# A change to a kernel

A Trainium2 kernel in raw Bass. Each change is traced through the code before it is run; then its result is given, and at the end why.

## The inputs

From the reference program:

~~~python
D_MODEL = 2048
BATCH = 1
SEQ = 512
DEPTH = 2
D_MIX = D_MODEL
MLA_HEADS = 6
QK_NOPE = 128
QK_ROPE = 64
QK_HEAD = QK_NOPE + QK_ROPE
V_HEAD = 128
Q_LORA = 512
KV_LORA = 256
MLA_WIDTH = MLA_HEADS * V_HEAD
ROPE_THETA = 10000.0
Q_BLOCK = 128
CONV_WIDTH = 512
CONV_K = 31
SSD_HEADS = 12
SSD_HEAD_DIM = 64
SSD_WIDTH = SSD_HEADS * SSD_HEAD_DIM
SSD_GROUPS = 2
SSD_STATE = 128
SSD_CONV_K = 4
SSD_CHUNK = 128
SSD_XBC = SSD_WIDTH + 2 * SSD_GROUPS * SSD_STATE
NORM_EPS = 1e-6
LN_EPS = 1e-5
IN_SPLITS = (Q_LORA, KV_LORA, QK_ROPE, MLA_WIDTH,
             2 * CONV_WIDTH, CONV_WIDTH,
             SSD_WIDTH, SSD_XBC, SSD_HEADS)
D_IN_PROJ = sum(IN_SPLITS)
kernel_name = 'hybrid_mla_conformer_ssd_parallel'
_drawn_inputs = setup_inputs
def setup_inputs(seed: int = 0) -> dict:
    key = jax.random.key(seed)
    ks = jax.random.split(key, 24)
    f32 = jnp.float32
    def nrm(k, shape, fan_in):
        return jax.random.normal(k, shape, f32) * (fan_in ** -0.5)
    def gain(k, shape):
        return 1.0 + 0.02 * jax.random.normal(k, shape, f32)
    def small(k, shape):
        return 0.02 * jax.random.normal(k, shape, f32)
    dt0 = jnp.exp(jax.random.uniform(ks[17], (DEPTH, SSD_HEADS), f32, math.log(1e-3), math.log(1e-1)))
    return {
        'x': jax.random.normal(ks[0], (BATCH, SEQ, D_MODEL), f32),
        'norm_g': gain(ks[1], (DEPTH, D_MODEL)),
        'w_in': nrm(ks[2], (DEPTH, D_MODEL, D_IN_PROJ), D_MODEL),
        'q_a_norm': gain(ks[3], (DEPTH, Q_LORA)),
        'w_q_b': nrm(ks[4], (DEPTH, Q_LORA, MLA_HEADS * QK_HEAD), Q_LORA),
        'kv_a_norm': gain(ks[5], (DEPTH, KV_LORA)),
        'w_kv_b': nrm(ks[6], (DEPTH, KV_LORA, MLA_HEADS * (QK_NOPE + V_HEAD)), KV_LORA),
        'q_norm': gain(ks[7], (DEPTH, QK_HEAD)),
        'k_norm': gain(ks[8], (DEPTH, QK_HEAD)),
        'conv_dw_w': nrm(ks[9], (DEPTH, CONV_K, CONV_WIDTH), CONV_K),
        'conv_dw_b': small(ks[10], (DEPTH, CONV_WIDTH)),
        'conv_ln_g': gain(ks[11], (DEPTH, CONV_WIDTH)),
        'conv_ln_b': small(ks[12], (DEPTH, CONV_WIDTH)),
        'conv_pw_w': nrm(ks[13], (DEPTH, CONV_WIDTH, CONV_WIDTH), CONV_WIDTH),
        'ssd_conv_w': nrm(ks[14], (DEPTH, SSD_CONV_K, SSD_XBC), SSD_CONV_K),
        'ssd_conv_b': small(ks[15], (DEPTH, SSD_XBC)),
        'ssd_dt_bias': dt0 + jnp.log(-jnp.expm1(-dt0)),
        'ssd_A_log': jnp.log(jax.random.uniform(ks[18], (DEPTH, SSD_HEADS), f32, 1.0, 16.0)),
        'ssd_D': gain(ks[19], (DEPTH, SSD_HEADS)),
        'ssd_norm_g': gain(ks[20], (DEPTH, SSD_WIDTH)),
        'w_out': nrm(ks[21], (DEPTH, D_MIX, D_MODEL), D_MIX),
    }
def setup_inputs(seed=0):
    import zlib
    import numpy as np
    out = dict(_drawn_inputs(seed))
    spreads = {}
    factors = {'q_a_norm': 8.0,
     'kv_a_norm': 8.0,
     'q_norm': 8.0,
     'k_norm': 8.0,
     'conv_dw_b': 6.513,
     'conv_ln_g': 8.0,
     'conv_ln_b': 8.0,
     'ssd_conv_b': 2.691,
     'ssd_D': 7.408,
     'ssd_norm_g': 3.996}
    for name, (base, spread) in spreads.items():
        noise = np.random.default_rng([zlib.crc32(name.encode()), seed]).standard_normal(out[name].shape)
        drawn = base * np.exp(spread * noise) if base else spread * noise
        out[name] = __import__('jax').numpy.asarray(drawn.astype(out[name].dtype))
    for name, factor in factors.items():
        out[name] = (out[name] * factor).astype(out[name].dtype)
    return out
~~~

## The kernel

This version passes the check below. Parts that the changes do not touch are left out, as marked.

~~~python
from contextlib import ExitStack
import math
import numpy as np
import concourse.bass as bass
from concourse import mybir
F32 = mybir.dt.float32
F32R = mybir.dt.float32r
ALU = mybir.AluOpType
ACT = mybir.ActivationFunctionType
AX_X = mybir.AxisListType.X
P = 128
D_MODEL, SEQ, DEPTH = 2048, 512, 2
HEADS, NOPE, ROPE, VDIM = 6, 128, 64, 128
QK_HEAD = NOPE + ROPE
Q_LORA, KV_LORA = 512, 256
CONV_WIDTH, CONV_K = 512, 31
SSD_HEADS, SSD_P, SSD_N, SSD_K = 12, 64, 128, 4
SSD_WIDTH = SSD_HEADS * SSD_P
NORM_EPS, LN_EPS = 1e-6, 1e-5
ROPE_THETA = 10000.0
KX = D_MODEL // P
NT = SEQ // P
GH = SSD_HEADS // 2
SCALE = 1.0 / math.sqrt(QK_HEAD)
_OFF = dict(zip(("cq", "ckv", "kpe", "gmla", "uconv", "gconv", "z", "xbc", "dt"),
# ... lines 26 to 40 left out
TILES = tiles_in()
XBC_CHANNELS = [3 * g + i if i < 3 else 6 + 2 * (i - 3) + g for g in range(2) for i in range(5)]
def hooks():
    h = {}
    def put(u, *task):
        h.setdefault(u, []).append(task)
    put(0, "rx")
    put(8, "cq_sum")
    put(12, "ckv_sum")
    put(13, "v", 0)
    put(14, "v", 1)
    put(15, "kd_turn")
    put(17, "acs")
    put(19, "acs_turn")
    for p in range(3):
        put(16 + 4 * p, "proj", p)
        put(18 + 4 * p, "head_sum", p)
    for u in range(28, 54):
        put(u, "attend", u - 28)
    for s in range(8):
        put(54 + 2 * s, "ssd_a", s)
        put(56 + 2 * s, "ssd_b", s)
    for u in range(56, 70, 2):
        h[u].sort(reverse=True)
    put(71, "ln_mean")
    put(74, "ln_var")
    for f in range(4):
        put(77 + f, "pw", f)
    return h
def steps():
    s, units, hk = [], [], hooks()
    def unit(*what):
        units.append(what)
        return len(units) - 1
    for j in range(len(TILES)):
        for half in range(2):
            s.append(("in", (j, half), [unit("in", j, half)]))
            for name, *args in hk.get(2 * j + half, []):
                own = []
                if name == "v":
                    own = [unit("v", args[0])]
                if name == "proj":
                    own = [unit("qn", args[0]), unit("qrkn", args[0])]
                if name == "pw":
                    own = [unit("pw", args[0])]
                s.append((name, tuple(args), own))
    s.append(("ssd_sum", (), []))
    for f in range(KX):
        for half in range(2):
            s.append(("out", (f, half), [unit("out", f, half)]))
    return s, units
STEPS, UNITS = steps()
def finished_in_attention(j):
    return TILES[j][0] == "xbc" and j <= 25
def tile_columns(j):
    return sum(n for _, n in TILES[j][2])
def unit_width(what):
    if what[0] == "in":
        return 8 * tile_columns(what[1])
    return {"v": 2 * 3 * VDIM, "qn": 1024, "qrkn": 1024, "pw": 4 * P, "out": 1024}[what[0]]
WIDTHS = [unit_width(w) for w in UNITS]
STARTS = np.cumsum([0] + [P * w for w in WIDTHS]).tolist()
NU = len(UNITS)
TILE_UNIT = [UNITS.index(("in", j, 1)) for j in range(len(TILES))] + [UNITS.index(("out", f, 1)) for f in range(KX)]
STAGE, RING = 2, 3
assert NU % STAGE == 0 and NU % RING == 0
PARAM_COLS = {}
# ... lines 108 to 113 left out
NPAR = _at
ACT_CHAIN, DVE_CHAIN = 32, 358
NCONST = 2 * SEQ + 3 * P
class Signal:
    def __init__(self, nc, ctx, name, per_layer, credit=0):
        self.name, self.per_layer, self.credit, self.made = name, per_layer, credit, 0
        self.sem = ctx.enter_context(nc.semaphore(name))
    def at(self, layer, n):
        return layer * self.per_layer + (self.credit + n)
    def next(self, layer):
        self.made += 1
        return self.at(layer, self.made)
def hybrid_kernel(nc, x, weights, params, consts, out, acs_rows):
    ctx = ExitStack()
    with ctx:
# ... lines 129 to 131 left out
        def region(size):
            at = used[0]
            used[0] += size + (-size) % 32
            assert used[0] <= nc.sbuf_usable_end, used[0]
            return at
        def sb(name, shape, dt=F32, at=None):
            size = 4 * int(np.prod(shape[1:]))
            return nc.alloc_sbuf_tensor_at(name, shape, dt, offset=region(size) if at is None else at)
        def ps(name):
            return ctx.enter_context(nc.psum_tensor(name, [P, SEQ], F32))
        hhi = sb("hhi", [P, KX, SEQ], F32R)
        hlo = sb("hlo", [P, KX, SEQ], F32R)
        at_xg = region(4 * KX * SEQ)
        xg = sb("xg", [P, KX, SEQ], F32, at_xg)
# ... lines 146 to 150 left out
        cos, sin = const[:, 0:SEQ], const[:, SEQ:2 * SEQ]
# ... lines 152 to 158 left out
        rcq = sb("rcq", [P, SEQ])
        rckv = sb("rckv", [P, SEQ])
        temp = sb("temp", [P, SEQ])
        temp2 = sb("temp2", [P, SEQ])
# ... lines 163 to 167 left out
        PADC = CONV_K - 1
# ... lines 169 to 182 left out
        QK = [[qk[p][:, i, :] for i in range(6)] for p in range(2)]
# ... lines 184 to 188 left out
        kr2 = sb("kr2", [P, SEQ])
        sqkp = sb("sqkp", [P, SEQ])
        e0 = region(8192)
        sqh = sb("sqh", [P, 4, SEQ], F32, e0)
# ... lines 193 to 201 left out
        sqz, csum = kr2, sqkp
# ... lines 203 to 208 left out
        S = [ps("S0"), ps("S1")]
        T = [ps("T0"), ps("T1")]
        M, O = ps("M"), ps("O")
        def par(name, i=0, n=1):
            at = PARAM_COLS[name][0] + i
            return pv[:, at:at + n]
        def sig(name, per_layer, credit=0):
            return Signal(nc, ctx, name, per_layer, credit)
        first_set, first_sq, first_added, pool_go = (ctx.enter_context(nc.semaphore(n))
# ... lines 218 to 228 left out
        unit_used = sig("unit_used", NU, credit=RING)
# ... lines 230 to 233 left out
        h_hi = sig("h_hi", 2 * KX)
        h_lo = sig("h_lo", 2 * KX)
# ... lines 236 to 263 left out
        head_sum = sig("head_sum", 12)
# ... lines 265 to 292 left out
        pw_taken = sig("pw_taken", 4)
        ssd_sq = sig("ssd_sq", 1)
        ssd_sum = sig("ssd_sum", 1)
        ssd_r = sig("ssd_r", 1)
        branch_ready = sig("branch_ready", 6)
# ... lines 298 to 320 left out
        def _(pool):
            pool.sem_inc(x_free.sem, 1)
            def go():
                pool.sem_inc(pool_go, 1)
            for i in range(8):
                pool.wait_ge(unit_used.sem, unit_used.at(0, 1 + i))
                go()
                pool.dma_start(out[:, 2 * i * SEQ:(2 * i + 2) * SEQ],
                               x[:, 2 * i * SEQ:(2 * i + 2) * SEQ]).then_inc(out_copied.sem, 16)
                pool.wait_ge(out_copied.sem, 16 * (i + 1))
            with pool.Fori(0, DEPTH) as layer:
                for name, args, own in STEPS:
# ... lines 333 to 337 left out
                    if name == "ssd_a":
# ... lines 339 to 346 left out
                        pool.dma_start(acsb[:, :, :].rearrange("p h l -> p (h l)"),
                                                      rows.to_broadcast([P, GH * P])).then_inc(acsb_loaded.sem, 16)
                    if name == "out" and args[1] == 0:
                        f = args[0]
                        if f == 0:
                            pool.wait_ge(ssd_taken.sem, ssd_taken.at(layer, 8))
                        if f >= 2:
                            pool.wait_ge(acc_taken.sem, acc_taken.at(layer, len(TILES) + f - 1))
                        go()
                        pool.dma_start(xr[f % 2][:, :], out[:, f * SEQ:(f + 1) * SEQ]).then_inc(res_loaded[f % 2].sem, 16)
                        if f >= 1:
                            pool.wait_ge(x_ready.sem, x_ready.at(layer, f))
                            go()
                            pool.dma_start(out[:, (f - 1) * SEQ:f * SEQ], xg[:, f - 1, :]).then_inc(x_stored.sem, 16)
                pool.wait_ge(x_ready.sem, x_ready.at(layer, KX))
                go()
                pool.dma_start(out[:, (KX - 1) * SEQ:KX * SEQ], xg[:, KX - 1, :]).then_inc(x_stored.sem, 16)
                pool.wait_ge(x_stored.sem, x_stored.at(layer, 16 * KX))
                pool.sem_inc(x_free.sem, 1)
        @block.tensor
        def _(pe):
            def three(out, a, b, c, d, start, stop):
                nc.tensor.matmul(out, a, c, start=start, stop=False)
                nc.tensor.matmul(out, a, d, start=False, stop=False)
                return nc.tensor.matmul(out, b, c, start=False, stop=stop)
            def full(out, a, b, start=True, stop=True):
                return nc.tensor.matmul(out, a, b, start=start, stop=stop)
            def w(u, at, n):
                return whi[u % RING][:, at:at + n], wlo[u % RING][:, at:at + n]
            pe.sem_inc(unit_used.sem, RING)
            pe.wait_ge(const_loaded.sem, 16)
            with pe.Fori(0, DEPTH) as layer:
                def total(signal, parts, bank):
                    last = None
                    for i, part in enumerate(parts):
                        last = full(bank[:, :], ones[:, :], part, i == 0, i == len(parts) - 1)
                    last.then_inc(signal.sem, 1)
                for name, args, own in STEPS:
                    for u in own:
                        pe.wait_ge(lo_done.sem, lo_done.at(layer, u + 1))
                    if name == "in":
# ... lines 388 to 391 left out
                        for k8 in range(8):
                            k = 8 * half + k8
                            if j == 0:
                                pe.wait_ge(h_lo.sem, h_lo.at(layer, k + 1))
                            last = three(acc[j % 2][0:m, :], *w(u, k8 * m, m), hhi[:, k, :], hlo[:, k, :],
                                         k == 0, k == KX - 1)
                        last.then_inc(unit_used.sem, 1)
                    elif name == "rx":
                        pe.wait_ge(sqx_ready.sem, sqx_ready.at(layer, 0))
# ... lines 401 to 425 left out
                    elif name == "v":
# ... lines 427 to 430 left out
                        for t in range(NT):
# ... lines 432 to 438 left out
                            if t < NT - 1:
                                last.then_inc(v_done.sem, 1)
                        last.then_inc(unit_used.sem, 1)
                    elif name == "proj":
                        p = args[0]
# ... lines 444 to 448 left out
                        for i in range(5):
# ... lines 450 to 460 left out
                            if i < 4:
                                last.then_inc(proj_done.sem, 1)
                        last.then_inc(unit_used.sem, 2)
                    elif name == "head_sum":
                        p = args[0]
                        pe.wait_ge(sq_ready.sem, sq_ready.at(layer, p + 1))
                        for i in range(4):
                            full((S + T)[i][:, :], ones[:, :], sqh[:, i, :]).then_inc(head_sum.sem, 1)
                    elif name == "attend":
                        n = args[0]
                        if n < 24:
# ... lines 472 to 479 left out
                            full(S[n % 2][:, 0:width], QK[p][h][:, q], QK[p][3 + h][:, 0:width], True, False)
                            full(S[n % 2][:, 0:width], QK[p][2][r, q], QK[p][5][r, 0:width], False, True).then_inc(scores_done.sem, 1)
                        if 1 <= n <= 24:
                            m = n - 1
# ... lines 484 to 538 left out
                    elif name == "pw":
                        f, u = args[0], own[0]
                        bank = [O, M][f % 2]
                        if f == 0:
                            pe.wait_ge(o_taken.sem, o_taken.at(layer, 24))
                            pe.wait_ge(conv_r.sem, conv_r.at(layer, 1))
                        if f >= 2:
                            pe.wait_ge(pw_taken.sem, pw_taken.at(layer, f - 1))
                        for k in range(4):
                            pe.wait_ge(pw_lo.sem, pw_lo.at(layer, k + 1))
                            last = three(bank[:, :], *w(u, k * P, P), pwhi[:, k, :], pwlo[:, k, :], k == 0, k == 3)
                        last.then_inc(unit_used.sem, 1)
                    elif name == "ssd_sum":
                        pe.wait_ge(ssd_sq.sem, ssd_sq.at(layer, 1))
                        pe.wait_ge(pw_taken.sem, pw_taken.at(layer, 4))
                        total(ssd_sum, [sqz[:, :]], M)
                    elif name == "out":
                        f, half = args
                        u, a = own[0], acc[(f + 1) % 2]
                        if half == 0:
                            pe.wait_ge(acc_taken.sem, acc_taken.at(layer, len(TILES) + f - 1))
                        for k8 in range(8):
                            i = 8 * half + k8
                            k = i
                            if f == 0:
                                pe.wait_ge(h_lo.sem, h_lo.at(layer, KX + i + 1))
                            last = three(a[:, :], *w(u, k8 * P, P), hhi[:, k, :], hlo[:, k, :], i == 0, i == KX - 1)
                        last.then_inc(unit_used.sem, 1)
        @block.scalar
        def _(act):
            act.wait_ge(const_loaded.sem, 16)
            for i in range(4):
                act.wait_ge(x_loaded[i].sem, 16)
                for k in range(4 * i, 4 * i + 4):
                    t = [temp, temp2][k % 2]
                    if k >= 2:
                        act.wait_ge(first_added, k - 1)
                    nc.scalar.activation(t[:, :], xg[:, k, :], ACT.Square).then_inc(first_sq, 1)
            with act.Fori(0, DEPTH) as layer:
                def a(signal, out, in_, func, **more):
                    signal = signal or act_chain
                    nc.scalar.activation(out, in_, func, **more).then_inc(signal.sem, 1)
                    act.wait_ge(signal.sem, signal.next(layer))
                def split(u):
                    if u >= NU:
                        return
                    act.wait_ge(stage_loaded[u % STAGE].sem, stage_loaded[u % STAGE].at(layer, 16 * (u // STAGE + 1)))
                    act.wait_ge(unit_used.sem, unit_used.at(layer, u - RING + 1))
                    w = WIDTHS[u]
                    nc.scalar.activation(whi[u % RING][:, 0:w], stage[u % STAGE][:, 0:w], ACT.Copy).then_inc(hi_done.sem, 1)
                def rsqrt(signal, out, total, n, eps, turn=None):
                    a(None, out, total, ACT.Ln, scale=1.0 / n, bias=eps_col[0:out.shape[0], eps:eps + 1])
                    a(signal, out, out, ACT.Exp, scale=-0.5)
# ... lines 592 to 596 left out
                for k in range(KX):
                    nc.scalar.activation(hhi[:, k, :], xg[:, k, :], ACT.Identity, scale=par("norm_g", k)).then_inc(h_hi.sem, 1)
                tanhs = [0]
                def tanh(scale=1.0, src=None):
                    tanhs[0] += 1
                    act.wait_ge(tanh_in.sem, tanh_in.at(layer, tanhs[0]))
                    a(tanh_done, temp2[:, :], temp[:, :] if src is None else src, ACT.Tanh, scale=scale)
                for name, args, own in STEPS:
                    for u in own:
                        split(u + RING)
                    if name == "in" and args[1] == 1:
                        kind, i, _ = TILES[args[0]]
                        if kind in ("cq", "ckv"):
                            act.wait_ge(acc_taken.sem, acc_taken.at(layer, args[0] + 1))
                            hi, g = (cqhi, "qa") if kind == "cq" else (ckvhi, "kva")
                            nc.scalar.activation(hi[:, i, :], temp[:, :], ACT.Identity, scale=par(g, i)).then_inc(cq_hi.sem, 1)
                        if kind == "kpe":
                            act.wait_ge(kr_half.sem, kr_half.at(layer, 1))
# ... lines 615 to 617 left out
                        if kind == "xbc":
                            ch = XBC_CHANNELS[i]
                            act.wait_ge(acc_taken.sem, acc_taken.at(layer, args[0] + 1))
                            nc.scalar.activation(xb[i // 5][:, i % 5, :], raw[:, 3:3 + SEQ], ACT.Identity,
                                                 scale=par("scw", SSD_K * ch + 3),
                                                 bias=par("scb", ch)).then_inc(tap3_done.sem, 1)
                            if not finished_in_attention(args[0]):
                                tanh(1.0, xb[i // 5][:, i % 5, :])
# ... lines 626 to 645 left out
                    elif name == "v":
                        hf = args[0]
                        for t in range(NT):
                            if t < NT - 1:
                                act.wait_ge(v_done.sem, v_done.at(layer, (NT - 1) * hf + t + 1))
                            else:
                                act.wait_ge(unit_used.sem, unit_used.at(layer, own[0] + 1))
                            nc.scalar.activation(value[:, t, 384 * hf:384 * hf + 384], (S + T)[t][:, 0:384],
                                                            ACT.Identity, scale=rkc[:, t:t + 1]).then_inc(v_taken.sem, 1)
# ... lines 655 to 660 left out
                    elif name == "head_sum":
                        p = args[0]
                        for i in range(4):
                            act.wait_ge(head_sum.sem, head_sum.at(layer, 4 * p + i + 1))
                            a(None, sqh[:, i, :], (S + T)[i][:, :], ACT.Ln, scale=1.0 / QK_HEAD, bias=eps_col[:, 0:1])
                        for i in range(4):
                            a(head_r, sqh[:, i, :], sqh[:, i, :], ACT.Exp, scale=-0.5)
                    elif name == "attend":
# ... lines 669 to 676 left out
                        if 1 <= n <= 24:
# ... lines 678 to 680 left out
                            if m >= 2:
                                act.wait_ge(o_done.sem, o_done.at(layer, m - 1))
                            nc.scalar.activation(probT[m % 2][:, 0:width], T[m % 2][:, 0:width], ACT.Copy).then_inc(probT_taken.sem, 1)
                        if n < 24:
                            width = (n % 4 + 1) * P
# ... lines 686 to 690 left out
                    elif name == "ssd_a":
# ... lines 692 to 698 left out
                        act.wait_ge(seg_in.sem, seg_in.at(layer, s + 1))
                        a(seg_exp, mt[:, :, :], mt[:, :, :], ACT.Exp)
                    elif name == "ln_var":
                        act.wait_ge(conv_sum.sem, conv_sum.at(layer, 2))
                        rsqrt(conv_r, rckv[:, :], M[:, :], CONV_WIDTH, 1)
                        for j in range(4):
                            tanh()
                            act.wait_ge(pw_in.sem, pw_in.at(layer, j + 1))
                            a(pw_hi, pwhi[:, j, :], cacc[:, j, :], ACT.Copy)
                    elif name == "ssd_sum":
                        act.wait_ge(unit_used.sem, unit_used.at(layer, TILE_UNIT[len(TILES) - 1] + 1))
                        act.wait_ge(ssd_sq.sem, ssd_sq.at(layer, 1))
                        for k in range(KX):
                            if k == 2:
                                act.wait_ge(ssd_sum.sem, ssd_sum.at(layer, 1))
                                rsqrt(ssd_r, rcq[:, :], M[:, :], SSD_WIDTH, 0)
                            if k >= 10:
                                act.wait_ge(branch_ready.sem, branch_ready.at(layer, k - 9))
                            nc.scalar.activation(hhi[:, k, :], xg[:, k, :], ACT.Copy).then_inc(h_hi.sem, 1)
        @block.vector
        def _(dve):
            nc.vector.memset(ones[:, :], 1.0).then_inc(first_set, 1)
            nc.vector.memset(eps_col[:, 0:1], NORM_EPS).then_inc(first_set, 1)
            nc.vector.memset(eps_col[:, 1:2], LN_EPS).then_inc(first_set, 1)
            dve.sem_inc(lo_done.sem, STAGE)
            dve.wait_ge(const_loaded.sem, 16)
            dve.wait_ge(first_set, 3)
            for k in range(KX):
                dve.wait_ge(first_sq, k + 1)
                t = [temp, temp2][k % 2]
                if k == 0:
                    nc.vector.tensor_copy(sqx, t[:, :]).then_inc(first_added, 1)
                else:
                    dve.wait_ge(first_added, k)
                    nc.vector.tensor_tensor(sqx, sqx, t[:, :], ALU.add).then_inc(first_added, 1)
            dve.wait_ge(first_added, KX)
            dve.sem_inc(x_ready.sem, KX)
            dve.sem_inc(sqx_ready.sem, 1)
            with dve.Fori(0, DEPTH) as layer:
                def d(signal, ins, go=False):
                    signal = signal or dve_chain
                    ins.then_inc(signal.sem, 1)
                    value = signal.next(layer)
                    if not go:
                        dve.wait_ge(signal.sem, value)
                def mark(signal):
                    dve.sem_inc(signal.sem, 1)
                    signal.made += 1
                def tt(signal, out, x, y, op, go=False):
                    d(signal, nc.vector.tensor_tensor(out, x, y, op), go)
                def ts(signal, out, x, s1, op0, s2=None, op1=None, go=False):
                    if op1 is None:
                        d(signal, nc.vector.tensor_scalar(out, x, s1, None, op0), go)
                    else:
                        d(signal, nc.vector.tensor_scalar(out, x, s1, s2, op0, op1), go)
                def stt(signal, out, x, s, y, op0, op1, go=False):
                    d(signal, nc.vector.scalar_tensor_tensor(out=out, in0=x, scalar=s, in1=y, op0=op0, op1=op1), go)
                def split(u):
                    if u >= NU:
                        return
                    dve.wait_ge(hi_done.sem, hi_done.at(layer, u + 1))
                    w = WIDTHS[u]
                    nc.vector.tensor_tensor(wlo[u % RING][:, 0:w], stage[u % STAGE][:, 0:w],
                                                       whi[u % RING][:, 0:w].bitcast(F32), ALU.subtract).then_inc(lo_done.sem, 1)
                tanhs = [0]
                def silu(signal, out, y):
                    if taps_open[0]:
                        convolve(1)
                    tanhs[0] += 1
                    dve.wait_ge(tanh_done.sem, tanh_done.at(layer, tanhs[0]))
                    stt(signal, out, temp2[:, :], 1.0, y, ALU.add, ALU.mult)
                def evac(j, out, half=False, rows=P):
                    dve.wait_ge(unit_used.sem, unit_used.at(layer, TILE_UNIT[j] + 1))
                    if j == 0:
                        dve.wait_ge(rx_ready.sem, rx_ready.at(layer, 1))
                        dve.wait_ge(x_free.sem, x_free.at(layer, 0))
                    if half:
                        stt(acc_taken, out, acc[j % 2][0:rows, :], 0.5, rx[0:rows, :], ALU.mult, ALU.mult)
                    else:
                        tt(acc_taken, out, acc[j % 2][0:rows, :], rx[0:rows, :], ALU.mult)
                def rope(x, rows):
                    tt(None, temp[0:rows, :], x[0:rows], cos[0:rows], ALU.mult)
                    for b in range(0, rows, 64):
                        for s, o in ((b, b + 32), (b + 32, b)):
                            tt(None, temp2[o:o + 32, :], x[s:s + 32], sin[s:s + 32], ALU.mult)
                taps_open = [False]
                taps = [(j + i, k) for j in (0, 2) for k in range(CONV_K) for i in range(2)]
                def convolve(n):
                    for _ in range(min(n, len(taps))):
                        j, k = taps.pop(0)
                        src = glu[:, j, k:k + SEQ]
                        wt = par("dww", CONV_K * j + k)
                        if k == 0:
                            ins = nc.vector.tensor_scalar(cacc[:, j, :], src, wt, par("dwb", j), ALU.mult, ALU.add)
                        else:
                            dve.wait_ge(tap_done.sem, tap_done.at(layer, CONV_K * 4 - len(taps) - 2))
                            ins = nc.vector.scalar_tensor_tensor(out=cacc[:, j, :], in0=src, scalar=wt,
                                                                 in1=cacc[:, j, :], op0=ALU.mult, op1=ALU.add)
                        ins.then_inc(tap_done.sem, 1)
                dve.wait_ge(params_ready.sem, params_ready.at(layer, 1))
                ts(None, par("scw", 0, 10 * SSD_K + 10), par("scw", 0, 10 * SSD_K + 10), 0.5, ALU.mult)
                for u in range(RING):
                    split(u)
                for k in range(KX):
                    dve.wait_ge(h_hi.sem, h_hi.at(layer, k + 1))
                    nc.vector.scalar_tensor_tensor(out=hlo[:, k, :], in0=xg[:, k, :], scalar=par("norm_g", k),
                                                           in1=hhi[:, k, :].bitcast(F32), op0=ALU.mult,
                                                           op1=ALU.subtract).then_inc(h_lo.sem, 1)
                def finish_xbc(i):
                    ch = XBC_CHANNELS[i]
                    o = xb[i // 5][:, i % 5, :]
                    dve.wait_ge(tap3_done.sem, tap3_done.at(layer, i + 1))
                    for k in range(3):
                        stt(tanh_in if k == 2 else None, o, raw[:, k:k + SEQ], par("scw", SSD_K * ch + k), o,
                            ALU.mult, ALU.add)
                    silu(xb_ready, o, o)
                for name, args, own in STEPS:
                    for u in own:
                        split(u + RING)
                    if name == "in" and args == (17, 0):
                        taps_open[0] = True
                    if name == "in" and args[1] == 0 and 34 <= 2 * args[0] < 54:
                        convolve(1)
                    if name == "in" and args[1] == 0 and 2 * args[0] >= 54:
                        convolve(2)
                    if name == "in" and args[1] == 1:
                        j = args[0]
                        kind, i, _ = TILES[j]
                        if kind in ("cq", "ckv"):
                            evac(j, temp[:, :])
                            sq = sqc if kind == "cq" else sqkv
                            if i == 0:
# ... lines 831 to 847 left out
                        elif kind in ("gmla", "gconv"):
                            if kind == "gconv" and i == 0:
                                dve.wait_ge(scores_done.sem, scores_done.at(layer, 24))
                            evac(j, temp[:, :], half=True)
                            mark(tanh_in)
                            silu(None, xg[:, i if kind == "gmla" else 6 + i, :], temp[:, :])
                        elif kind == "z":
                            evac(j, temp[:, :], half=True)
                            mark(tanh_in)
                            silu(None, temp[:, :], temp[:, :])
                            tt(None, xg[:, 10 + i, :], xg[:, 10 + i, :], temp[:, :], ALU.mult)
                            if i == 0:
                                tt(None, sqz[:, :], xg[:, 10, :], xg[:, 10, :], ALU.mult)
                            else:
                                tt(None, temp[:, :], xg[:, 10 + i, :], xg[:, 10 + i, :], ALU.mult)
                                tt(ssd_sq if i == 5 else None, sqz[:, :], sqz[:, :], temp[:, :], ALU.add)
                        elif kind == "ua":
                            if i == 0:
                                dve.wait_ge(unit_used.sem, unit_used.at(layer, UNITS.index(("qrkn", 2)) + 1))
                            d(None, nc.vector.memset(glu[:, i, 0:PADC], 0.0))
                            evac(j, glu[:, i, PADC:PADC + SEQ], half=True)
                        elif kind == "ug":
# ... lines 870 to 900 left out
                    elif name == "proj":
                        p = args[0]
                        for i in range(5):
                            if i == 4 or (p == 2 and i == 3):
                                dve.wait_ge(unit_used.sem, unit_used.at(layer, own[1] + 1))
                            else:
                                dve.wait_ge(proj_done.sem, proj_done.at(layer, 4 * p + i + 1))
                            proj_scale = rcq if i < 3 else rckv
                            tt(proj_taken, QK[p][i], (S + T + [M])[i][:, :], proj_scale[:, :], ALU.mult)
                        dve.wait_ge(sq_part.sem, sq_part.at(layer, p + 1))
                        tt(None, sqh[0:64, 0, :], sqh[0:64, 0, :], temp2[0:64, :], ALU.add)
                        tt(None, sqh[64:128, 1, :], sqh[64:128, 1, :], temp2[64:128, :], ALU.add)
                        tt(None, sqh[0:64, 2, :], sqh[0:64, 2, :], sqkp[0:64, :], ALU.add)
                        tt(sq_ready, sqh[0:64, 3, :], sqh[0:64, 3, :], sqkp[0:64, :], ALU.add)
                    elif name == "head_sum":
                        p = args[0]
                        q = QK[p]
                        dve.wait_ge(head_r.sem, head_r.at(layer, 4 * p + 4))
                        dve.wait_ge(kr_both.sem, kr_both.at(layer, 1))
                        for h in range(2):
                            r = slice(64 * h, 64 * h + 64)
                            stt(None, q[h], q[h], par("qn"), sqh[:, h, :], ALU.mult, ALU.mult)
                            stt(None, q[2][r], q[2][r], par("qr")[r], sqh[r, h, :], ALU.mult, ALU.mult)
                            stt(None, q[3 + h], q[3 + h], par("kn"), sqh[:, 2 + h, :], ALU.mult, ALU.mult)
                            tt(None, q[5][r], kr2[r, :], sqh[r, 2 + h, :], ALU.mult)
                        rope(q[2], P)
                        tt(qk_ready, q[2], temp[:, :], temp2[:, :], ALU.add)
                    elif name == "attend":
                        n = args[0]
                        if n < 24:
                            qb, width = n % 4, (n % 4 + 1) * P
                            dve.wait_ge(scores_done.sem, scores_done.at(layer, n + 1))
                            diag = S[n % 2][:, qb * P:(qb + 1) * P]
                            tt(None, diag, diag, mask, ALU.add)
                            d(None, nc.vector.tensor_reduce(rmax, S[n % 2][:, 0:width], AX_X, ALU.max))
                            ts(max_ready, negm, rmax, -SCALE, ALU.mult)
                        if 2 <= n:
                            m = n - 2
                            h, q = m // 4, slice((m % 4) * P, (m % 4 + 1) * P)
                            dve.wait_ge(o_done.sem, o_done.at(layer, m + 1))
                            tt(o_taken, xg[:, h, q], O[:, q], xg[:, h, q], ALU.mult)
                        if n < 24:
                            if n >= 8:
                                convolve(2)
                            dve.wait_ge(exp_done.sem, exp_done.at(layer, n + 1))
                            d(rinv_ready, nc.vector.reciprocal(rinv, rsum))
                        if n % 2 == 1 and finished_in_attention((n + 27) // 2):
                            finish_xbc(TILES[(n + 27) // 2][1])
                        elif n >= 8:
                            convolve(2)
                    elif name == "ssd_a":
                        s = args[0]
                        g, c = s // NT, s % NT
                        own_t = slice(12 * c + 6 * g, 12 * c + 6 * g + 6)
                        b = slice(c * P, c * P + P)
                        dve.wait_ge(acsb_loaded.sem, acsb_loaded.at(layer, 16 * (s + 1)))
                        dve.wait_ge(acs_ready.sem, acs_ready.at(layer, 1))
                        if s:
# ... lines 959 to 1009 left out
                    elif name == "ln_var":
                        dve.wait_ge(conv_r.sem, conv_r.at(layer, 1))
                        ts(None, par("lng", 0, 8), par("lng", 0, 8), 0.5, ALU.mult)
                        for i in range(4):
                            tt(None, temp[:, :], cacc[:, i, :], rckv[:, :], ALU.mult)
                            ts(None, temp[:, :], temp[:, :], par("lng", i), ALU.mult, par("lnb", i), ALU.add)
                            mark(tanh_in)
                            silu(pw_in, cacc[:, i, :], temp[:, :])
                            dve.wait_ge(pw_hi.sem, pw_hi.at(layer, i + 1))
                            tt(pw_lo, pwlo[:, i, :], cacc[:, i, :], pwhi[:, i, :].bitcast(F32), ALU.subtract)
                    elif name == "pw":
                        f = args[0]
                        dve.wait_ge(unit_used.sem, unit_used.at(layer, own[0] + 1))
                        tt(pw_taken, xg[:, 6 + f, :], [O, M][f % 2][:, :], xg[:, 6 + f, :], ALU.mult)
                    elif name == "ssd_sum":
                        for k in range(10):
                            dve.wait_ge(h_hi.sem, h_hi.at(layer, KX + k + 1))
                            nc.vector.tensor_tensor(hlo[:, k, :], xg[:, k, :], hhi[:, k, :].bitcast(F32),
                                                    ALU.subtract).then_inc(h_lo.sem, 1)
                            if k >= 4:
                                if k == 4:
                                    dve.wait_ge(ssd_r.sem, ssd_r.at(layer, 1))
                                stt(branch_ready, xg[:, 6 + k, :], xg[:, 6 + k, :], par("sng", k - 4), rcq[:, :],
                                    ALU.mult, ALU.mult)
                        for k in range(10, KX):
                            dve.wait_ge(h_hi.sem, h_hi.at(layer, KX + k + 1))
                            nc.vector.tensor_tensor(hlo[:, k, :], xg[:, k, :], hhi[:, k, :].bitcast(F32),
                                                    ALU.subtract).then_inc(h_lo.sem, 1)
                    elif name == "out" and args[1] == 1:
                        f = args[0]
                        n = len(TILES) + f + 1
                        dve.wait_ge(unit_used.sem, unit_used.at(layer, TILE_UNIT[n - 1] + 1))
                        dve.wait_ge(res_loaded[f % 2].sem, res_loaded[f % 2].at(layer, 16 * (f // 2 + 1)))
                        if f == 0:
                            dve.wait_ge(h_lo.sem, h_lo.at(layer, 2 * KX))
                        tt(acc_taken, xg[:, f, :], acc[(f + 1) % 2][:, :], xr[f % 2][:, :], ALU.add)
                        mark(x_ready)
                        if f == 0:
# ... lines 1048 to 1052 left out
def host_weights(w_in, w_q_b, w_kv_b, conv_pw_w, w_out):
# ... lines 1054 to 1057 left out
    w_out = w_out.reshape(DEPTH, KX, P, D_MODEL)
    def rows(blocks):
        return blocks.transpose(0, 2, 1, 3).reshape(DEPTH, P, -1)
    out = []
# ... lines 1062 to 1084 left out
    def feature(v):
        return v.reshape(DEPTH, -1, P).transpose(0, 2, 1)
    def taps(v):
        return v.reshape(DEPTH, v.shape[1], -1, P).transpose(0, 3, 2, 1).reshape(DEPTH, P, -1)
    def twice(v):
        return np.concatenate([v, v], axis=1)[:, :, None]
    def every(v):
        return np.broadcast_to(v[:, None, :], (DEPTH, P, v.shape[1]))
    qn, kn = a["q_norm"], a["k_norm"]
# ... lines 1094 to 1103 left out
def host_consts():
    half = ROPE // 2
    freq = np.float32(ROPE_THETA) ** (-np.arange(half, dtype=np.float32) / np.float32(half))
    angle = np.arange(SEQ, dtype=np.float32)[:, None] * freq[None, :].astype(np.float32)
    c, s = np.cos(angle).T.astype(np.float32), np.sin(angle).T.astype(np.float32)
    i = np.arange(P)
    return np.concatenate([
        np.concatenate([c, c, c, c]), np.concatenate([s, -s, s, -s]), np.eye(P),
        (i[:, None] <= i[None, :]), np.where(i[None, :] <= i[:, None], 0.0, -1e30)], axis=1).astype(np.float32)
def kernel(x, **a):
# ... lines 1114 to 1124 left out
    args = [nc.dram_tensor(n, v.shape, F32, kind="ExternalInput").ap() for n, v in arrays.items()]
    args.append(nc.dram_tensor("y_features", (P, KX * SEQ), F32, kind="ExternalOutput").ap())
    args.append(nc.dram_tensor("acs_rows", (NT * SSD_HEADS, P), F32).ap())
# ... lines 1128 to 1131 left out
~~~

## The check

Each version is built for the chip and then run in the instruction-level simulator with its race detector on. The run must end, and the outputs must be finite and agree with the reference within bounds. A version can fail by a data race, a semaphore race, a deadlock, NaN or inf, wrong values, a read of memory that it has not written, or a refusal by the build. The simulator fills memory that was never written with NaN and refuses most reads of bytes that still belong to an earlier tile.

## Change 1, to the kernel above

~~~diff
--- before.py
+++ after.py
@@ -53,8 +53,12 @@
     put(17, "acs")
     put(19, "acs_turn")
     for p in range(3):
+        put(18 + 4 * p, "head_sum", p)
+        put(19 + 4 * p, "head_apply", p, 0)
+        put(20 + 4 * p, "head_apply", p, 1)
+        put(21 + 4 * p, "rotate", p)
+    for p in range(3):
         put(16 + 4 * p, "proj", p)
-        put(18 + 4 * p, "head_sum", p)
     for u in range(28, 54):
         put(u, "attend", u - 28)
     for s in range(8):
@@ -63,7 +67,7 @@
     for u in range(56, 70, 2):
         h[u].sort(reverse=True)
     put(71, "ln_mean")
-    put(74, "ln_var")
+    put(73, "ln_var")
     for f in range(4):
         put(77 + f, "pw", f)
     return h
@@ -84,10 +88,11 @@
                 if name == "pw":
                     own = [unit("pw", args[0])]
                 s.append((name, tuple(args), own))
-    s.append(("ssd_sum", (), []))
     for f in range(KX):
         for half in range(2):
             s.append(("out", (f, half), [unit("out", f, half)]))
+            if (f, half) == (0, 0):
+                s.append(("ssd_sum", (), []))
     return s, units
 STEPS, UNITS = steps()
 def finished_in_attention(j):
@@ -705,13 +710,15 @@
                             tanh()
                             act.wait_ge(pw_in.sem, pw_in.at(layer, j + 1))
                             a(pw_hi, pwhi[:, j, :], cacc[:, j, :], ACT.Copy)
+                    elif name == "out" and args == (0, 0):
+                        act.wait_ge(unit_used.sem, unit_used.at(layer, TILE_UNIT[len(TILES) - 1] + 1))
+                        act.wait_ge(pw_taken.sem, pw_taken.at(layer, 4))
+                        for k in range(8):
+                            nc.scalar.activation(hhi[:, k, :], xg[:, k, :], ACT.Copy).then_inc(h_hi.sem, 1)
                     elif name == "ssd_sum":
-                        act.wait_ge(unit_used.sem, unit_used.at(layer, TILE_UNIT[len(TILES) - 1] + 1))
-                        act.wait_ge(ssd_sq.sem, ssd_sq.at(layer, 1))
-                        for k in range(KX):
-                            if k == 2:
-                                act.wait_ge(ssd_sum.sem, ssd_sum.at(layer, 1))
-                                rsqrt(ssd_r, rcq[:, :], M[:, :], SSD_WIDTH, 0)
+                        act.wait_ge(ssd_sum.sem, ssd_sum.at(layer, 1))
+                        rsqrt(ssd_r, rcq[:, :], M[:, :], SSD_WIDTH, 0)
+                        for k in range(8, KX):
                             if k >= 10:
                                 act.wait_ge(branch_ready.sem, branch_ready.at(layer, k - 9))
                             nc.scalar.activation(hhi[:, k, :], xg[:, k, :], ACT.Copy).then_inc(h_hi.sem, 1)
@@ -777,10 +784,11 @@
                     else:
                         tt(acc_taken, out, acc[j % 2][0:rows, :], rx[0:rows, :], ALU.mult)
                 def rope(x, rows):
-                    tt(None, temp[0:rows, :], x[0:rows], cos[0:rows], ALU.mult)
+                    tt(None, temp[0:rows, :], x[0:rows], cos[0:rows], ALU.mult, go=True)
                     for b in range(0, rows, 64):
                         for s, o in ((b, b + 32), (b + 32, b)):
-                            tt(None, temp2[o:o + 32, :], x[s:s + 32], sin[s:s + 32], ALU.mult)
+                            tt(None, temp2[o:o + 32, :], x[s:s + 32], sin[s:s + 32], ALU.mult,
+                               go=(b, o) != (rows - 64, b))
                 taps_open = [False]
                 taps = [(j + i, k) for j in (0, 2) for k in range(CONV_K) for i in range(2)]
                 def convolve(n):
@@ -804,6 +812,11 @@
                     nc.vector.scalar_tensor_tensor(out=hlo[:, k, :], in0=xg[:, k, :], scalar=par("norm_g", k),
                                                            in1=hhi[:, k, :].bitcast(F32), op0=ALU.mult,
                                                            op1=ALU.subtract).then_inc(h_lo.sem, 1)
+                def split_branch(first, end):
+                    for k in range(first, end):
+                        dve.wait_ge(h_hi.sem, h_hi.at(layer, KX + k + 1))
+                        nc.vector.tensor_tensor(hlo[:, k, :], xg[:, k, :], hhi[:, k, :].bitcast(F32),
+                                                ALU.subtract).then_inc(h_lo.sem, 1)
                 def finish_xbc(i):
                     ch = XBC_CHANNELS[i]
                     o = xb[i // 5][:, i % 5, :]
@@ -818,7 +831,7 @@
                     if name == "in" and args == (17, 0):
                         taps_open[0] = True
                     if name == "in" and args[1] == 0 and 34 <= 2 * args[0] < 54:
-                        convolve(1)
+                        convolve(2)
                     if name == "in" and args[1] == 0 and 2 * args[0] >= 54:
                         convolve(2)
                     if name == "in" and args[1] == 1:
@@ -856,6 +869,8 @@
                             mark(tanh_in)
                             silu(None, temp[:, :], temp[:, :])
                             tt(None, xg[:, 10 + i, :], xg[:, 10 + i, :], temp[:, :], ALU.mult)
+                            if i == 5:
+                                split_branch(0, 3)
                             if i == 0:
                                 tt(None, sqz[:, :], xg[:, 10, :], xg[:, 10, :], ALU.mult)
                             else:
@@ -912,17 +927,18 @@
                         tt(None, sqh[64:128, 1, :], sqh[64:128, 1, :], temp2[64:128, :], ALU.add)
                         tt(None, sqh[0:64, 2, :], sqh[0:64, 2, :], sqkp[0:64, :], ALU.add)
                         tt(sq_ready, sqh[0:64, 3, :], sqh[0:64, 3, :], sqkp[0:64, :], ALU.add)
-                    elif name == "head_sum":
-                        p = args[0]
+                    elif name == "head_apply":
+                        p, h = args
                         q = QK[p]
                         dve.wait_ge(head_r.sem, head_r.at(layer, 4 * p + 4))
                         dve.wait_ge(kr_both.sem, kr_both.at(layer, 1))
-                        for h in range(2):
-                            r = slice(64 * h, 64 * h + 64)
-                            stt(None, q[h], q[h], par("qn"), sqh[:, h, :], ALU.mult, ALU.mult)
-                            stt(None, q[2][r], q[2][r], par("qr")[r], sqh[r, h, :], ALU.mult, ALU.mult)
-                            stt(None, q[3 + h], q[3 + h], par("kn"), sqh[:, 2 + h, :], ALU.mult, ALU.mult)
-                            tt(None, q[5][r], kr2[r, :], sqh[r, 2 + h, :], ALU.mult)
+                        r = slice(64 * h, 64 * h + 64)
+                        stt(None, q[h], q[h], par("qn"), sqh[:, h, :], ALU.mult, ALU.mult, go=True)
+                        stt(None, q[2][r], q[2][r], par("qr")[r], sqh[r, h, :], ALU.mult, ALU.mult, go=True)
+                        stt(None, q[3 + h], q[3 + h], par("kn"), sqh[:, 2 + h, :], ALU.mult, ALU.mult, go=True)
+                        tt(None, q[5][r], kr2[r, :], sqh[r, 2 + h, :], ALU.mult)
+                    elif name == "rotate":
+                        q = QK[args[0]]
                         rope(q[2], P)
                         tt(qk_ready, q[2], temp[:, :], temp2[:, :], ALU.add)
                     elif name == "attend":
@@ -940,13 +956,13 @@
                             dve.wait_ge(o_done.sem, o_done.at(layer, m + 1))
                             tt(o_taken, xg[:, h, q], O[:, q], xg[:, h, q], ALU.mult)
                         if n < 24:
-                            if n >= 8:
+                            if n >= 6:
                                 convolve(2)
                             dve.wait_ge(exp_done.sem, exp_done.at(layer, n + 1))
                             d(rinv_ready, nc.vector.reciprocal(rinv, rsum))
                         if n % 2 == 1 and finished_in_attention((n + 27) // 2):
                             finish_xbc(TILES[(n + 27) // 2][1])
-                        elif n >= 8:
+                        elif n >= 6:
                             convolve(2)
                     elif name == "ssd_a":
                         s = args[0]
@@ -1021,20 +1037,17 @@
                         f = args[0]
                         dve.wait_ge(unit_used.sem, unit_used.at(layer, own[0] + 1))
                         tt(pw_taken, xg[:, 6 + f, :], [O, M][f % 2][:, :], xg[:, 6 + f, :], ALU.mult)
+                    elif name == "out" and args == (0, 0):
+                        split_branch(3, 8)
                     elif name == "ssd_sum":
-                        for k in range(10):
-                            dve.wait_ge(h_hi.sem, h_hi.at(layer, KX + k + 1))
-                            nc.vector.tensor_tensor(hlo[:, k, :], xg[:, k, :], hhi[:, k, :].bitcast(F32),
-                                                    ALU.subtract).then_inc(h_lo.sem, 1)
-                            if k >= 4:
-                                if k == 4:
-                                    dve.wait_ge(ssd_r.sem, ssd_r.at(layer, 1))
-                                stt(branch_ready, xg[:, 6 + k, :], xg[:, 6 + k, :], par("sng", k - 4), rcq[:, :],
-                                    ALU.mult, ALU.mult)
+                        split_branch(8, 10)
+                        dve.wait_ge(ssd_r.sem, ssd_r.at(layer, 1))
                         for k in range(10, KX):
-                            dve.wait_ge(h_hi.sem, h_hi.at(layer, KX + k + 1))
-                            nc.vector.tensor_tensor(hlo[:, k, :], xg[:, k, :], hhi[:, k, :].bitcast(F32),
-                                                    ALU.subtract).then_inc(h_lo.sem, 1)
+                            stt(branch_ready, xg[:, k, :], xg[:, k, :], par("sng", k - 10), rcq[:, :], ALU.mult,
+                                ALU.mult, go=k < KX - 1)
+                            if k >= 12:
+                                split_branch(k - 2, k - 1)
+                        split_branch(KX - 2, KX)
                     elif name == "out" and args[1] == 1:
                         f = args[0]
                         n = len(TILES) + f + 1
~~~

### Trace

1. The diff in order.
- `hooks`: `head_sum` stays at 18+4p. New `head_apply` at 19 and 20+4p, `rotate` at 21+4p, all put before `proj`. `ln_var` moves from 74 to 73.
- `steps`: `ssd_sum` moves from before `out (0,0)` to just after it.
- Scalar: a new branch for `out (0,0)` writes `hhi` 0..7 and increments `h_hi`. `ssd_sum` keeps the rsqrt and `hhi` 8..15.
- `rope`: `go=True` on all but its last op (`temp`, `temp2`, `dve_chain`).
- Vector: new helper `split_branch` (`h_hi` wait, `hlo` write, `h_lo` increment).
- `convolve(1)` becomes `convolve(2)`, and `n >= 8` becomes `n >= 6` twice (`cacc`, `tap_done`).
- z tile 5: `split_branch(0, 3)` is inserted before the last `sqz` ops.
- `head_apply` and `rotate` divide the old Vector `head_sum` (`QK`, `sqh`, `kr2`).
- Vector `out (0,0)` does `split_branch(3, 8)`. `ssd_sum` is reordered (`xg` 10..15, `branch_ready`).

2. Hooks at a shared unit. For p=0: `head_sum` 18, `head_apply` 19 and 20, `rotate` 21. `proj 1` also sits at 20, and the first loop puts `head_apply 0 1` ahead of it. Does `proj 1` overwrite `sqh` before `head_apply (0,1)` reads it? On Vector the order is head_apply, then proj. Scalar's squares of proj 1 are in left-out lines, so their guard cannot be seen; nothing is concluded from it. `rotate 0` reads `q[2]` of `qk[0]`, while proj 1 writes `qk[1]`: disjoint.

3. `rope` with `go`. For rows=128 the pairs are (0,o=32), (0,o=0), (64,o=96), (64,o=64). The test `(b, o) != (rows - 64, b)` is false only for (64,64), the last, which waits. With rows=64 the last is (0,0), which also waits. Each `next` value counts every earlier `dve_chain` increment, so the final wait covers all five ops. The ops write disjoint rows of `temp2` and none reads another's output. Closed.

4. `head_apply` with `go`. Writes go to `q[h]`, `q[2][r]`, `q[3+h]`, `q[5][r]`, four different destinations, each read only by its own op. The last waits for the cumulative count. `rotate` follows both halves. Closed.

5. `ssd_sum` on Vector. `branch_ready` numbers 1..6 for k=10..15. Scalar waits `k - 9`, i.e. 1 for k=10 and 6 for k=15. `split_branch(10,11)` runs at k=12, up to (13,14) at k=15, then (14,16). No stt op needs an `h_hi` that waits for its own or a later `branch_ready`. For k=12, `h_hi` 27 needs `branch_ready` 1, already issued. Closed.

6. Unit numbers. Tiles by width are cq 4, ckv 2, gmla 6, conv u 8, gconv 4, z 6, xbc 10, plus kpe and dt. `tiles_in` is left out. 42 tiles would give 84+2+6+4+32 = 128 units, which fails `NU % RING == 0`. 41 tiles (kpe and dt sharing one) give 82+12+32 = 126, divisible by 2 and 3. So the `in` units together with v, proj and pw are 0..93, and `out (0,0)` owns unit U = 94.

7. Who feeds Tensor's `out (0,0)`? For f=0 it runs `pe.wait_ge(h_lo.sem, h_lo.at(layer, KX + i + 1))`, so its first wait is 17 in layer 0. The normalisation phase leaves `h_lo` at 16. Seventeen comes from `split_branch(0, 3)`, whose first line waits `h_hi.at(layer, KX + 1)` = 17. The normalisation phase leaves `h_hi` at 16 as well. The increment to 17 is the first activation of Scalar's new `out (0,0)` branch.

8. What does Scalar do before that activation? The step loop begins
`for u in own: split(u + RING)`
and for this step `own` = [94], so `split(97)` comes first. 97 < 126, so there is no early return. Inside is
`act.wait_ge(unit_used.sem, unit_used.at(layer, u - RING + 1))`
with u = 97, i.e. `at(0, 95)` = 3 + 95 = 98.

9. Can `unit_used` reach 98 otherwise? It starts with RING = 3 from Tensor. Each unit adds one, counting proj's increment of 2 for two units. After units 0..93 it is 97. The 98th is `last.then_inc(unit_used.sem, 1)` of unit 94, `out (0,0)` itself, whose matmuls wait for `h_lo` 17 through 24. Could the credit make the wait one slot looser than it reads? `split(0)` waits 3 - 2 = 1, already met. `split(3)` waits 3 + 1 = 4, which is completion of unit 0. So `split(97)` does require completion of unit 94: it reuses `whi[97 % 3]` = `whi[1]`, the slot of 94.

10. The cycle is therefore: Scalar in `split(97)` waits for Tensor's unit 94. Tensor's unit 94 waits for `h_lo` 17 from Vector. Vector in `split_branch(0, 3)` waits for `h_hi` 17, which Scalar issues only after `split(97)`. In the earlier order `ssd_sum` had `own` = [] and preceded `out (0,0)`, so all sixteen `h_hi` increments were issued before `split(97)`. The move puts the first eight behind it, and the later eight too.

11. Does another engine or semaphore break it? The only Scalar increments of `h_hi` in the printed lines are the normalisation loop, this branch and `ssd_sum`, which follows it. Even if z tile 5 stood elsewhere in TILES, or Vector skipped ahead, `h_hi` 17 would still sit behind Scalar's wait. Pool's `res_loaded` and `x_ready` play no part. The Trainium skill's architecture page describes separate instruction streams per engine synchronised by semaphores, so no stream can pass its own wait.

12. Remaining places. The tap counts: `convolve` is bounded by `min(n, len(taps))`, so more calls cannot overrun. Whether the additional early calls run before their `glu` channels are written depends partly on left-out lines. The scalar wait for `pw_taken` 4 (pw at units 77..80) is met before the last tile's second half.

13. Weighing. The possible hazards of steps 2 and 12 depend on unseen lines. The circle of step 10 is certain on every schedule and met in layer 0, before any output is completed. The forecast is that the engines stop for ever at `out (0,0)`.

Verdict before the run: it deadlocks (chance of passing: 2 in 100).

### Result

The version deadlocked.

~~~text
DeadlockException: Deadlock detected!
simulate(): machine quiescent with 13 timeline(s) still parked — deadlock:
  Core 0: DVE waits for ACT, ACT waits for PE, PE waits for DVE.
  The program has branches, so an instruction said to be still to come may never run.
  Core 0: DVE is stuck at I-10560 (TensorTensor, kernel.py:818): h_hi (Sem124) is 16 and must be >= 17. ACT I-5778 (Activation, kernel.py:603) adds 1 on each pass of its loop, and ACT is stuck in that loop at I-7332; 31 more instructions would add to it.
  Core 0: ACT is stuck at I-7332 (Activation, kernel.py:593): unit_used (Sem119) is 97 and must be >= 98. PE I-1470 (Matmult, kernel.py:376) adds 1 on each pass of its loop, and PE is stuck in that loop at I-4747; 122 more instructions would add to it.
  Core 0: PE is stuck at I-4747 (Matmult, kernel.py:374): h_lo (Sem125) is 16 and must be >= 17. DVE I-7625 (TensorScalarPtr, kernel.py:812) adds 1 on each pass of its loop, and DVE is stuck in that loop at I-10560; 3
~~~

## Trying a fix

Step 10 holds: ACT's split(97) wants unit_used 98 (is 97), PE wants h_lo 17, DVE h_hi 17. Vector would stick likewise, its split(97) preceding split_branch(3, 8). A repair must put both before split(97); a step owning no unit, ahead of out (0,0), does.

~~~diff
--- before.py
+++ after.py
@@ -89,4 +89,5 @@
                     own = [unit("pw", args[0])]
                 s.append((name, tuple(args), own))
+    s.append(("branch", (), []))
     for f in range(KX):
         for half in range(2):
@@ -711,5 +712,5 @@
                             act.wait_ge(pw_in.sem, pw_in.at(layer, j + 1))
                             a(pw_hi, pwhi[:, j, :], cacc[:, j, :], ACT.Copy)
-                    elif name == "out" and args == (0, 0):
+                    elif name == "branch":
                         act.wait_ge(unit_used.sem, unit_used.at(layer, TILE_UNIT[len(TILES) - 1] + 1))
                         act.wait_ge(pw_taken.sem, pw_taken.at(layer, 4))
@@ -1038,5 +1039,5 @@
                         dve.wait_ge(unit_used.sem, unit_used.at(layer, own[0] + 1))
                         tt(pw_taken, xg[:, 6 + f, :], [O, M][f % 2][:, :], xg[:, 6 + f, :], ALU.mult)
-                    elif name == "out" and args == (0, 0):
+                    elif name == "branch":
                         split_branch(3, 8)
                     elif name == "ssd_sum":
~~~

Scalar issues h_hi 17 to 24 and Vector h_lo 17 to 24 before either reaches split(97), so unit 94 can finish. ssd_sum still follows out (0,0) and supplies h_lo 25 to 32 before split(98). Totals stay 32 per layer and unit numbers do not move. The new name must fall through the left-out branches; Vector's z tile 5 must likely be last, and the early taps may hide a race. A pass is likely. Chance of passing: 86 in 100.

The patched version passed the check.

The run confirms that the first eight copies and `split_branch(3, 8)`, placed in a step that owns no unit, remove the circle. This cures the fault: the wait for a free slot stays, and `ssd_sum` still follows `out (0,0)`. Only the place of the eight copies and of `split_branch(3, 8)` differs from the change. That z tile 5 comes last and that left-out branches pass the new name over were guesses at unseen lines. The patched version was not run on a chip.

## Why change 1 failed

The deciding rule comes from the code: an engine cannot issue what stands behind its own unmet wait, and the loop puts `split(u + RING)` ahead of the body of any step that owns a unit.

The original kernel was protected because `ssd_sum`, with `own` = [], preceded `out (0,0)`.

A chip would hang too (not run): the Trainium skill's architecture page gives each engine its own instruction stream, synchronised only through semaphores.

The trace in hindsight. The forecast of a deadlock was right. Steps 8 to 10 decided it, and they hold. Step 6 inferred 41 tiles because `tiles_in` is left out; 97 - 3 = 94 completed units agrees with it. The trace followed Scalar's `split(97)` but not Vector's, which stood ahead of `split_branch(3, 8)` and had to be passed by as well. Two doubts rested on left-out lines: the guard on `sqh` in step 2, and the earlier taps in step 12. The failing run got past both places in layer 0 with no report on either. The patched version keeps both changes and passes, so neither is a fault the check sees.

To carry over. When a step that produces an operand is moved behind, or into, a step that owns a ring unit, check what the loop's prefetch split waits for first, on each engine that runs one. If that wait can be met only after the unit that consumes the operand has finished, the engines wait in a circle.
